# A change to a kernel

A Trainium2 kernel in raw Bass. Each change is traced through the code before it is run; then its result is given, and at the end why.

## The inputs

From the reference program:

~~~python
D_MODEL = 1024
BATCH = 1
SEQ = 512
DEPTH = 2
N_MEM = 256
NORM_EPS = 1e-6
ROPE_THETA = 500000.0
HEAD_DIM = 64
ROT_DIM = HEAD_DIM // 4
BLOCK = 128
LRU_WIDTH = D_MODEL
LRU_HEADS = 4
LRU_HEAD_DIM = LRU_WIDTH // LRU_HEADS
CONV_WIDTH = 4
LRU_C = 8.0
B_HEADS = 8
B_WIDTH = B_HEADS * HEAD_DIM
DILATED_PATTERN = ((128, 1), (512, 4), (2048, 16))
C_HEADS = 16
C_KV_HEADS = 2
C_WINDOW = 128
C_Q_WIDTH = C_HEADS * HEAD_DIM
C_KV_WIDTH = C_KV_HEADS * HEAD_DIM
C_QKV = C_Q_WIDTH + 2 * C_KV_WIDTH
XA_HEADS = 4
XA_HEAD_DIM = 128
XA_WIDTH = XA_HEADS * XA_HEAD_DIM
D_FF = -(-8 * D_MODEL // (3 * 256)) * 256
AB_IN = 2 * LRU_WIDTH + 3 * B_WIDTH
AB_SPLITS = (LRU_WIDTH, 2 * LRU_WIDTH, 2 * LRU_WIDTH + B_WIDTH, 2 * LRU_WIDTH + 2 * B_WIDTH)
AB_OUT = LRU_WIDTH + B_WIDTH
N_EVEN = (DEPTH + 1) // 2
N_ODD = DEPTH // 2
NEG = -1e30
kernel_name = "hybrid_rglru_dilated_swa_sink_block"
~~~

The reference program's inputs, by name, type and shape:

~~~text
x: float32 [1, 512, 1024]
mem: float32 [1, 256, 1024]
mix_norm: float32 [2, 1024]
ab_w_in: float32 [1, 1024, 3584]
lru_conv_w: float32 [1, 4, 1024]
lru_conv_b: float32 [1, 1024]
lru_wa: float32 [1, 4, 256, 256]
lru_ba: float32 [1, 4, 256]
lru_wx: float32 [1, 4, 256, 256]
lru_bx: float32 [1, 4, 256]
lru_lambda: float32 [1, 1024]
ab_w_out: float32 [1, 1536, 1024]
c_w_qkv: float32 [1, 1024, 1280]
c_b_qkv: float32 [1, 1280]
c_sinks: float32 [1, 16]
c_w_out: float32 [1, 1024, 1024]
c_b_out: float32 [1, 1024]
xa_norm: float32 [2, 1024]
xa_mem_norm: float32 [2, 1024]
xa_wq: float32 [2, 1024, 512]
xa_wkv: float32 [2, 1024, 1024]
xa_wo: float32 [2, 512, 1024]
ffn_norm: float32 [2, 1024]
ffn_w_gate_up: float32 [2, 1024, 5632]
ffn_w_down: float32 [2, 2816, 1024]
final_norm: float32 [1024]
~~~

## The kernel

This version passes the check below. Parts that the changes do not touch are left out, as marked.

~~~python
import concourse.bass as bass
from concourse import mybir
from contextlib import ExitStack
F32 = mybir.dt.float32
F32R = mybir.dt.float32r
ALU = mybir.AluOpType
ACT = mybir.ActivationFunctionType
AX = mybir.AxisListType
P = 128
T = 512
D = 1024
DB = D // P
TB = T // P
M = 256
MB = M // P
LRU_HEADS = 4
B_HEADS = 8
C_HEADS = 16
HD = 64
XH = 4
D_FF = 2816
EPS = 1e-6
LRU_C = 8.0
CONV = 4
NEG = -1e30
BANK = 512
SLOTS = 4
CHUNK = (12, 10)
STAGES = [("in_x", 2, 4), ("in_q", 1, 4), ("gates", 4, 1), ("in_k", 1, 4),
          ("in_v", 1, 4), ("mixer", 2, 6), ("out0", 2, 6)]
for _l in (0, 1):
    if _l:
        STAGES += [("qkv_q0", 1, 4), ("qkv_kv", 1, 2), ("window", 2, 4), ("out1", 2, 4)]
    STAGES += [(f"xq{_l}", 1, 4), (f"xattn{_l}", 2, 2), (f"xo{_l}", 2, 2),
               (f"up{_l}0", CHUNK[0] // 2, 4), (f"down{_l}0", 2, CHUNK[0] // 2),
               (f"up{_l}1", CHUNK[1] // 2, 4), (f"down{_l}1", 2, CHUNK[1] // 2)]
GROUP0, UNIT0, GROUPS = {}, {}, {}
_g = _u = 0
for _n, _ng, _nu in STAGES:
    GROUP0[_n], UNIT0[_n], GROUPS[_n] = _g, _u, _ng
    _g += _ng
    _u += _ng * _nu
UNITS = _u
LAST_BY_TOKEN = 3
OUT0_ROWS = (4, 0, 1, 2, 3, 5)
STEPS, Y_UNITS = 12, 8
PAIRS, Q_UNITS = C_HEADS // 2, 4
PACKS = ((0, 1, 2, 8), (3, 4, 5), (6, 7))
PACK0 = 64
SPREAD1 = (PACK0 + 176, PACK0 + 48, 32)
# ... lines 51 to 56 stand in the diff
                                                ("ba", DB), ("bx", DB), ("lam", DB), ("b_qkv", 10), ("b_out", DB),
                                                ("sinks", C_HEADS), ("eps", 1)]:
    COL[_n] = _c
    _c += _w
NCOL = _c
FIRST_TURN = {2: 2, 4: 3, 6: 4, 7: 5}
WARM = 18
QUARTERS = 4
def split_turns(second, end):
    if end - second == 2:
        return {-1: end, 2: end + 1, 3: end + 2, 5: end + 3, 7: end + 4, DB: end + 6}
    return {-1: second + 3, 0: min(second + 4, end + 2), 1: min(second + 5, end + 2), 2: min(second + 6, end + 2),
            3: end + 2, 5: end + 3, 7: end + 4, DB: end + 6}
def xattn_plan():
    return dict(scores=[(i, 0, M, M * i) for i in range(TB)], reduces=[(0, TB, M)], probs=[(M * i, M) for i in range(TB)],
                turns=[(M * i + P * j, BANK * j + P * i) for j in range(MB) for i in range(TB)],
                t_width=MB * BANK, values=[(j, BANK * j, 0, T, j == 0) for j in range(MB)], width=TB * M)
def window_plan():
    chunks = ((0, 1), (2, 3))
    first = [max(i - 1, 0) for i in range(TB)]
    wide = [P * (i - first[i] + 1) for i in range(TB)]
    start = [sum(wide[:i]) for i in range(TB)]
    blocks = [[(i, j, start[i] + P * (j - first[i])) for i in c for j in range(first[i], i + 1)] for c in chunks]
    return dict(chunks=chunks, first=first, wide=wide, start=start, base=[start[c[0]] for c in chunks], blocks=blocks,
                c_wide=[P * len(b) for b in blocks], width=sum(wide))
def mixer_plan():
    chunks = ((0, 1), (2,), (3,))
    start = [P * i * (i + 1) // 2 for i in range(TB)]
    blocks = [[(i, j, start[i] + P * j) for i in c for j in range(i + 1)] for c in chunks]
    return dict(chunks=chunks, start=start, base=[start[c[0]] for c in chunks], blocks=blocks,
                c_wide=[P * len(b) for b in blocks], width=10 * P)
def trunk(nc, x, mem, w_in, w_gates, w_out0, w_qkv, w_out1, xa_wq, xa_wkv, xa_wo, w_gate_up, w_down,
          vectors, gains, mask0, mask1, rope_cos, rope_sin, identity, out):
    ctx = ExitStack()
    with ctx:
        base = 16512
        top = [base]
        def at(name, shape, dt, offset):
            return nc.alloc_sbuf_tensor_at(name, shape, dt, offset=offset)
# ... lines 96 to 105 left out
        z_const = zone(0)
# ... lines 107 to 112 left out
        f_hi = at("f_hi", [P, CHUNK[0], T], F32R, z_fh)
        f_lo = at("f_lo", [P, CHUNK[0], T], F32R, z_fl)
        lru_r = at("lru_r", [P, DB, T], F32, z_fh)
        lru_a = at("lru_a", [P, DB, T], F32, z_fl)
        mem_hi = [at("mem_hi0", [P, DB, M], F32R, z_y), f_hi[:, 8:12, :].rearrange("p a (b n) -> p (a b) n", n=M)]
        mem_lo = [at("mem_lo0", [P, DB, M], F32R, z_y + 8192), f_lo[:, 8:12, :].rearrange("p a (b n) -> p (a b) n", n=M)]
        xc = at("xc", [P, DB, T], F32, z_x)
        q1 = at("q1", [P, DB, T], F32, z_x)
        ff_g = at("ff_g", [P, 2, T], F32, z_y)
        ff_u = at("ff_u", [P, 2, T], F32, z_y + 4096)
        pack = [at(f"pack{i}", [P, T], F32, z_y + 2048 * i) for i in range(2)]
        rope1 = [at(f"rope1_{i}", [P, T], F32, z_y + 4096 + 2048 * i) for i in range(2)]
        mem_x1 = at("mem_x1", [P, DB, M], F32, z_y + 8192)
        mem_x0 = at("mem_x0", [P, DB, M], F32, z_v)
        mem_sq = at("mem_sq", [P, DB, M], F32, z_y + 8192)
        q0 = at("q0", [P, 4, T], F32, z_q)
        qx_hi, qx_lo = at("qx_hi", [P, 4, T], F32R, z_v), at("qx_lo", [P, 4, T], F32R, z_q)
        mk_hi, mk_lo = at("mk_hi", [P, XH, M], F32R, z_k), at("mk_lo", [P, XH, M], F32R, z_mk)
        mv_hi, mv_lo = at("mv_hi", [P, MB, 512], F32R, z_k + 4096), at("mv_lo", [P, MB, 512], F32R, z_mv)
        xpad = [at(f"xpad{i}", [P, T + CONV], F32, z_k + 2080 * i) for i in range(2)]
        k0 = at("k0", [P, 4, T], F32, z_k)
        k1 = at("k1", [P, 2, T], F32, z_k)
        m1 = at("m1", [P, 2 * TB * P], F32, z_k + 4096)
        rope0 = [at(f"rope0_{i}", [P, T], F32, z_fh + 2048 * (8 + i)) for i in range(2)]
        pack0 = [at(f"pack0_{i}", [P, T], F32, o) for i, o in enumerate((z_fh + 2048 * 11, z_fl + 2048 * 8))]
        m0 = at("m0", [P, TB * P], F32, z_fl + 2048 * 11)
        v0 = at("v0", [P, TB, 512], F32, z_v)
        k1_in = at("k1_in", [P, T], F32, z_v)
        v1_t = at("v1_t", [P, T], F32, z_v + 2048)
        v1 = at("v1", [P, TB, P], F32, z_v + 4096)
        mk = at("mk", [P, XH, M], F32, z_mk)
        mv = at("mv", [P, MB, 512], F32, z_mv)
        gate_i = at("gate_i", [P, 2, T], F32, z_mk)
        lru_d = at("lru_d", [P, 4, T], F32, z_mk)
        y_in = at("y_in", [P, 2, T], F32, z_mv)
        gain = at("gain", [P, D], F32, z_x + 8192)
        row_sq = at("row_sq", [P, 2 * TB, BANK], F32, z_zh)
        y_out = at("y_out", [P, TB, D], F32, z_zl)
        sq = at("sq", [P, 2, T], F32, z_const)
# ... lines 152 to 158 stand in the diff
        neg_sinks = at("neg_sinks", [P, C_HEADS], F32, z_small + 32)
        root = at("root", [P, 1], F32, z_small + 4640)
        stat = at("stat", [P, 3, 6, TB], F32, z_small + 256)
        cos_t = at("cos_t", [P, T], F32, z_small + 544)
        sin_t = at("sin_t", [P, T], F32, z_small + 2592)
        rms_tok = at("rms_tok", [P, 2 * TB], F32, z_small + 4672)
# ... lines 165 to 170 stand in the diff
        def bank(group, m):
            return (group % 2) * 4 + m
        def sem(name):
            return ctx.enter_context(nc.semaphore(name))
        def v(name, m=0, n=1):
            return vec[:, COL[name] + m:COL[name] + m + n]
        s_ident, s_vec, s_rope, s_mask = [sem(n) for n in ("s_ident", "s_vec", "s_rope", "s_mask")]
        s_x = [sem(f"s_x_quarter{i}") for i in range(QUARTERS)]
        s_mem = sem("s_mem")
        s_raw = [sem(f"s_raw{i}") for i in range(SLOTS)]
        s_begun = sem("s_weight_begun")
        s_hi = sem("s_weight_hi")
        s_lo = sem("s_weight_lo")
        s_used = sem("s_weight_used")
        s_free = [sem("s_banks_free0"), sem("s_banks_free1")]
        s_done = {n: sem(f"s_done_{n}") for n, _, _ in STAGES if n[:2] not in ("up", "do") and "attn" not in n and n not in ("mixer", "window")}
        s_done |= {n: sem(f"s_done_{n}") for n in ("down00", "down01", "down10")}
        s_ff = sem("s_ff_tiles")
        s_ff_gate, s_ff_silu, s_ff_up = sem("s_ff_gate"), sem("s_ff_silu"), sem("s_ff_up")
        s_ff_prod, s_ff_hi, s_ff_lo = sem("s_ff_prod"), sem("s_ff_hi"), sem("s_ff_lo")
# ... lines 191 to 196 stand in the diff
        s_rms = sem("s_rms")
        s_tok_sum, s_tok_rms, s_tok = sem("s_token_sum"), sem("s_token_rms"), sem("s_token_rstd")
        s_qk = sem("s_qk_scaled")
        s_rstd = sem("s_rstd")
        s_dve, s_act = sem("s_dve_chain"), sem("s_act_chain")
        s_const = sem("s_const")
        s_xp, s_c0, s_xc = sem("s_x_scaled"), sem("s_conv_first"), sem("s_conv")
        s_xch, s_xcl = sem("s_conv_hi"), sem("s_conv_lo")
        s_y_done, s_y, s_yg = sem("s_y_done"), sem("s_y_scaled"), sem("s_gelu")
        s_sp_e, s_sp = sem("s_exp_lambda"), sem("s_softplus")
        s_gate, s_gx = sem("s_gate_i"), sem("s_gated_input")
        s_at, s_lq, s_ls = sem("s_decay"), sem("s_one_minus_a2"), sem("s_input_scale")
        s_rec, s_rech, s_recl = sem("s_rec"), sem("s_rec_hi"), sem("s_rec_lo")
        s_v0 = sem("s_v0")
        s_qkv1, s_qkv1b, s_q1_done = sem("s_qkv1"), sem("s_qkv1_biased"), sem("s_q1_done")
        s_pack, s_spread = [sem(f"s_pack{i}") for i in range(3)], [sem(f"s_spread{i}") for i in range(3)]
        s_rot = sem("s_packs_rotated")
        s_v1p, s_v1 = sem("s_v1_turned"), sem("s_v1")
        s_ms, s_mem_sum = sem("s_mem_rms"), sem("s_mem_sum")
        s_mh, s_ml = sem("s_mem_hi"), sem("s_mem_lo")
        s_xh, s_xl = sem("s_cross_hi"), sem("s_cross_lo")
        s_pth = sem("s_prob_turned_hi")
        s_rows, s_fin_o = [sem("s_rows_left"), sem("s_rows_right")], [sem("s_final_left"), sem("s_final_right")]
        s_gained, s_mean = sem("s_left_gained"), sem("s_left_mean")
        s_out = sem("s_out")
        ATTN = {}
        for name in ("xattn0", "xattn1"):
            a = dict(name=name, heads=XH, **xattn_plan())
            a["bank"] = lambda i, g=GROUP0[name]: (i + 4 * (g % 2)) % 8
            a["o_banks"] = [a["bank"](i) for i in (6, 7)]
            a["prob"] = [at(f"prob_{name}{i}", [P, a["width"]], F32, z_zh + 4 * a["width"] * i) for i in range(3)]
            z_turned = z_zh + 12 * a["width"]
            homes = [z_turned, z_turned + 8 * a["t_width"], z_x]
            a["prob_th"] = [at(f"prob_th_{name}{i}", [P, a["t_width"]], F32R, o) for i, o in enumerate(homes)]
            a["prob_tl"] = [at(f"prob_tl_{name}{i}", [P, a["t_width"]], F32R, o + 4 * a["t_width"]) for i, o in enumerate(homes)]
            assert z_turned + 16 * a["t_width"] <= z_raw
            for s in ("scores", "max", "read", "exp", "rden", "prob", "turned", "pt", "head", "o_hi", "o_lo",
                      "filler", "filled"):
# ... lines 235 to 242 left out
        mx["prob"] = [at(f"prob_mixer{n}", [P, mx["width"]], F32, o)
                      for n, o in enumerate(early + early[:2] + [z_zh + 4 * wide, z_zh + 5 * wide])]
        early = [z_fl + wide, z_fl + 2 * wide]
        mx["prob_t"] = [at(f"prob_t_mixer{n}", [P, mx["width"]], F32, o)
                        for n, o in enumerate(early + early + [z_zh + wide * i for i in range(4)])]
# ... lines 248 to 269 left out
        wn["prob"] = [at(f"prob_window{n}", [P, wn["width"]], F32, o) for n, o in enumerate(homes)]
# ... lines 271 to 293 left out
        def _(sp):
# ... lines 295 to 331 left out
            def keys_rest():
                sp.wait_ge(s_qkv1b, 5)
                for e, r in enumerate((slice(0, HD - ROT), slice(HD + ROT, P))):
                    for half, to in enumerate((slice(0, HD - ROT), slice(HD + ROT, P))):
# ... lines 336 to 404 left out
        def _(pool):
            def normalise(a, n):
                pool.wait_ge(a["s_rden"], n + 1)
                for i, (c, w) in enumerate(a["probs"]):
# ... lines 409 to 489 left out
        def _(pe):
# ... lines 491 to 497 left out
            def group(g_static, g, u0_static, u0, units, rhs, done, n=T, before=None, hook=None, first=0, last=None,
                      attention_told=False, only=False, hook_at=None):
                for j in range(first, units if last is None else last):
# ... lines 501 to 507 left out
                    half = (u0_static + j) % SLOTS
                    for x_, (m, kk) in enumerate(order):
                        k = 2 * j + kk
                        if before and m == 0:
                            before(k)
                        if hook and (j, x_) == (hook_at or (min(2, units - 1), 4)):
                            hook()
                        hi, lo = rhs(k)
                        ins = product(ps[:, bank(g_static, m), 0:n], half, kk, P * m, P * (m + 1), hi, lo,
                                      k == 0, k == 2 * units - 1, x_ == 0 and not (attention_told and j == 0))
                        if j == units - 1 and kk == 1:
                            ins.then_inc(done, 1)
            def stage(name, units, rhs, done, ready=None, norm=None, first=0):
                g0, u0, ng = GROUP0[name], UNIT0[name], GROUPS[name]
                hook = (lambda: (memory_sum if norm == "mem" else norm_sum)(norm, g0 + 1)) if norm else None
                group(g0, g0, u0, u0, units, rhs, done, before=ready, hook=hook, first=first, only=ng == 1,
                      hook_at={"mix0": (3, 2), "mem": (3, 4)}.get(norm))
                if norm == "mem":
                    pe.wait_ge(s_ms, 7)
                elif norm and ng > 1:
                    pe.wait_ge(s_rms, NORM[norm] + 1)
                if norm == "mix0":
                    pe.wait_ge(s_tok_rms, 1)
                rest, at_g, at_u = ng - 1, g0 + 1, u0 + units
                def body(i):
                    for s in range(2):
                        group(at_g + s, at_g + s + 2 * i, at_u + units * s, at_u + units * s + 2 * units * i,
                              units, rhs, done)
                if 2 * units % SLOTS == 0:
                    if rest // 2:
                        loop(pe, rest // 2, body)
                    if rest % 2:
                        group(at_g + rest - 1, at_g + rest - 1, at_u + units * (rest - 1),
                              at_u + units * (rest - 1), units, rhs, done)
                else:
                    for s in range(rest):
                        group(at_g + s, at_g + s, at_u + units * s, at_u + units * s, units, rhs, done)
            def ahead(name, units, rhs, done, ready, told=True):
                g0, u0 = GROUP0[name], UNIT0[name]
# ... lines 547 to 553 stand in the diff
                    for t in range(TB):
                        ins = pe.matmul(ps[:, bank(g, 2), t:t + 1], acc[:, t * P:(t + 1) * P], ones[:, 0:1],
                                        start=True, stop=True)
                    ins.then_inc(s_tok_sum, 1)
                if norm[:2] == "xa":
                    for t in range(TB):
# ... lines 560 to 565 stand in the diff
                pe.wait_ge(s_ms, 5)
                pe.wait_ge(s_free[g % 2], free_needed(g))
                pe.matmul(ps[:, bank(g, 2), 0:M], ones[:], mem_rstd[:], start=True, stop=True)
                for t in range(MB):
                    ins = pe.matmul(ps[:, bank(g, 3), t:t + 1], mem_rstd[:, t * P:(t + 1) * P], ones[:, 0:1],
                                    start=True, stop=True)
                ins.then_inc(s_mem_sum, 1)
            def z(k):
                return z_hi[:, k, :], z_lo[:, k, :]
            def f(k):
                return f_hi[:, k, :], f_lo[:, k, :]
            def z_ready(norm):
                return lambda k: pe.wait_ge(s_zl, NORM[norm] * DB + k + 1)
            def attention(a, l, fill, next_unit):
                g = GROUP0[a["name"]]
                pe.wait_ge(s_free[g % 2], free_needed(g))
                def scores(n):
                    if n == 0:
                        pe.wait_ge(s_xl, 8 * l + 2)
                    pe.wait_ge(s_xl, 8 * l + 2 + n + 1)
                    if n >= 2:
                        pe.wait_ge(a["s_read"], n - 1)
                    b0 = BANK * (a["bank"](0) + 2 * (n % 2))
                    for i, k0_, nk, c in a["scores"]:
                        o = flat[:, b0 + c:b0 + c + nk]
                        qh, ql = qx_hi[:, n, i * P:(i + 1) * P], qx_lo[:, n, i * P:(i + 1) * P]
                        kh, kl = mk_hi[:, n, k0_:k0_ + nk], mk_lo[:, n, k0_:k0_ + nk]
                        ins = pe.matmul(o, qh, kh, start=True, stop=False)
                        if n == 0 and i == 0:
                            ins.then_inc(s_used, 1)
                        pe.matmul(o, qh, kl, start=False, stop=False)
                        ins = pe.matmul(o, ql, kh, start=False, stop=True)
                    ins.then_inc(a["s_scores"], 1)
                def turns(n):
                    pe.wait_ge(a["s_prob"], n + 1)
                    if n >= 1:
                        pe.wait_ge(a["s_pt"], 2 * n)
                    t0 = a["bank"](4) * BANK
# ... lines 604 to 675 left out
            pe.wait_ge(s_const, 1)
            def warm(count):
                for _ in range(count):
                    pe.matmul(ps[:, 3, 0:P], ones[:], ones[:], start=True, stop=True)
            warm(WARM)
            stage("in_x", 4, z, s_done["in_x"], ready=z_ready("mix0"), norm="mix0")
            stage("in_q", 4, z, s_done["in_q"], norm="mem")
# ... lines 683 to 687 left out
            def values_by_token():
                g, u0 = GROUP0["in_v"], UNIT0["in_v"]
                pe.wait_ge(s_free[g % 2], free_needed(g))
                for j in range(4):
                    pe.wait_ge(s_lo, u0 + j + 1)
                    slot = (u0 + j) % SLOTS
                    for t in range(TB):
                        o = ps[:, bank(g, t), :]
# ... lines 696 to 722 left out
            def mixer_turns(p, e, c):
# ... lines 724 to 732 left out
                for x_, (i, j, src) in enumerate(mx["blocks"][c]):
# ... lines 734 to 736 left out
            def mixer_values(p):
# ... lines 738 to 742 left out
                for x_, (i, j, src) in enumerate(blocks):
# ... lines 744 to 788 left out
            for l in (0, 1):
                if l:
                    stage("qkv_q0", 4, z, s_done["qkv_q0"], ready=z_ready("mix1"), norm="mix1")
                    pe.wait_ge(s_rms, NORM["mix1"] + 1)
                    g, u0 = GROUP0["qkv_kv"], UNIT0["qkv_kv"]
                    pe.wait_ge(s_free[g % 2], free_needed(g))
                    for j in range(2):
                        pe.wait_ge(s_lo, u0 + j + 1)
                        half = (u0 + j) % SLOTS
                        for m in range(2):
                            for q_ in range(4):
                                k = 4 * j + q_
                                c0 = 256 * (q_ // 2) + P * m
                                ins = product(ps[:, bank(g, m), :], half, q_ % 2, c0, c0 + P, *z(k), k == 0, k == DB - 1,
# ... lines 803 to 821 left out
                    def window_turns(p, e, c):
# ... lines 823 to 830 left out
                        for x_, (i, j, src) in enumerate(wn["blocks"][c]):
# ... lines 832 to 834 left out
                    def window_values(p):
# ... lines 836 to 840 left out
                        for x_, (i, j, src) in enumerate(blocks):
# ... lines 842 to 939 left out
                stage(f"xq{l}", 4, z, s_done[f"xq{l}"], ready=z_ready(f"xa{l}"), norm=f"xa{l}")
# ... lines 941 to 944 left out
                for c in range(2):
                    stage(f"up{l}{c}", 4, z, s_ff, ready=z_ready(f"ffn{l}") if c == 0 else None,
                          norm=f"ffn{l}" if c == 0 else None)
# ... lines 948 to 952 left out
            def turn_residual(half):
                pe.wait_ge(s_free[(last_g + half) % 2], free_needed(last_g + half))
                for t in range(TB):
                    for m in range(4):
                        pe.matmul(ps[:, bank(last_g + half, t), P * m:P * (m + 1)], h[:, 4 * half + m, P * t:P * (t + 1)],
                                  ident[:], start=m == 0, stop=False, is_transpose=True, skip_group_check=True)
            def rows_of_unit(half, j, t):
                u = last_u + last_units * half + j
                o = ps[:, bank(last_g + half, t), :]
# ... lines 962 to 987 left out
        def _(dve):
# ... lines 989 to 991 left out
            def low_part(u, u_static):
                slot = u_static % SLOTS
                dve.wait_ge(s_hi, u + 1)
                dve.tensor_tensor(w_lo[:, slot], raw[:, slot], w_hi[:, slot].bitcast(F32), ALU.subtract).then_inc(s_lo, 1)
            def low_to(u1):
                for u in range(told[0], min(u1, UNITS)):
                    low_part(u, u)
                told[0] = max(told[0], min(u1, UNITS))
            def residual(norm, done, bias=None, group0=0, norm_next=True, units=()):
                turn = split_turns(*units) if done else {}
                def low(m):
                    dve.wait_ge(s_zh, NORM[norm] * DB + m + 1)
                    dve.scalar_tensor_tensor(z_lo[:, m, :], h[:, m, :], v(f"g_{norm}", m), z_hi[:, m, :].bitcast(F32),
                                             ALU.mult, ALU.subtract).then_inc(s_zl, 1)
                    dve.wait_ge(s_sq, NORM[norm] * DB + m + 1)
                    if m == 0:
                        ins = dve.tensor_copy(acc[:], sq[:, 0, :])
                    else:
                        ins = dve.tensor_tensor(acc[:], acc[:], sq[:, m % 2, :], ALU.add)
                    if m == DB - 1:
                        ins.then_inc(s_acc, 1)
                    else:
                        link(ins)
                if done:
                    low_to(turn[-1])
                for m in range(DB if done else 0):
                    dve.wait_ge(done, m + 1)
                    b = bank(group0 + m // 4, m % 4)
                    if bias:
                        ins = dve.scalar_tensor_tensor(h[:, m, :], ps[:, b, :], v(bias, m), h[:, m, :], ALU.add, ALU.add)
                    else:
                        ins = dve.tensor_tensor(h[:, m, :], ps[:, b, :], h[:, m, :], ALU.add)
                    link(ins)
                    dve.nop().then_inc(s_free[b // 4], 1)
                    if norm_next:
                        dve.nop().then_inc(s_h, 1)
                        if m:
                            low(m - 1)
                    low_to(turn.get(m, 0))
                if norm_next:
                    for m in range(DB - 1 if done else 0, DB):
# ... lines 1033 to 1038 stand in the diff
                dve.wait_ge(s_rms, NORM[norm] + 1)
                if norm[:2] == "xa":
                    link(dve.reciprocal(rms_q[:, TB:], rms_q[:, TB:]))
                    dve.tensor_scalar(rms_q[:, 0:TB], rms_q[:, TB:], P ** -0.5, None, ALU.mult).then_inc(s_rstd, 1)
                else:
                    dve.reciprocal(rstd[:], sq[:, 0, :]).then_inc(s_rstd, 1)
                dve.wait_ge(s_rstd, NORM[norm] + 1)
            def scaled(dst, g, m, done, count, free=1):
                dve.wait_ge(done, count)
                b = bank(g, m)
                link(dve.tensor_tensor(dst, ps[:, b, :], rstd[:], ALU.mult))
                dve.nop().then_inc(s_free[b // 4], free)
            def rotate(rows, tmp, tiles):
                r = slice(0, 32 * tiles)
                swap = list(range(8, 16)) + list(range(8)) + list(range(24, 32)) + list(range(16, 24))
                link(dve.stream_shuffle(tmp[0][r, :], rows[r, :], swap))
                dve.tensor_tensor(tmp[1][r, :], rows[r, :], cos_t[r, :], ALU.mult)
                link(dve.tensor_tensor(tmp[0][r, :], tmp[0][r, :], sin_t[r, :], ALU.mult))
                dve.tensor_tensor(rows[r, :], tmp[1][r, :], tmp[0][r, :], ALU.add).then_inc(s_rot, 1)
            def memory_squares():
                dve.wait_ge(s_ms, 4)
                for n in (4, 2):
                    link(dve.tensor_tensor(mem_sq[:, 0:n, :], mem_sq[:, 0:n, :], mem_sq[:, n:2 * n, :], ALU.add))
                dve.tensor_tensor(mem_rstd[:], mem_sq[:, 0, :], mem_sq[:, 1, :], ALU.add).then_inc(s_ms, 1)
            def memory_one_over_rms():
                dve.wait_ge(s_ms, 7)
                link(dve.reciprocal(mem_rstd[:], mem_rstd[:]))
                link(dve.reciprocal(small[:, 0:2], small[:, 2:4]))
            def memory_low(l, tiles=range(DB)):
                for m in tiles:
                    dve.wait_ge(s_mh, DB * l + m + 1)
                    dve.scalar_tensor_tensor(mem_lo[l][:, m, :], (mem_x0, mem_x1)[l][:, m, :], v(f"g_mem{l}", m),
                                             mem_hi[l][:, m, :].bitcast(F32), ALU.mult, ALU.subtract).then_inc(s_ml, 1)
            def keys_scaled(a):
                for n in range(XH):
                    dve.wait_ge(a["s_filler"], n // 2 + 1)
                    dve.tensor_tensor(mk[:, n, :], ps[:, a["k_banks"][n // 2], (n % 2) * M:(n % 2 + 1) * M], mem_rstd[:],
                                      ALU.mult).then_inc(a["s_filled"], 1)
            def keys_low(l):
                for b in range(2):
                    dve.wait_ge(s_xh, 8 * l + b + 1)
                    dve.tensor_tensor(mk_lo[:, 2 * b:2 * b + 2, :], mk[:, 2 * b:2 * b + 2, :],
                                      mk_hi[:, 2 * b:2 * b + 2, :].bitcast(F32), ALU.subtract).then_inc(s_xl, 1)
            def values_low(a, l, t):
                dve.wait_ge(s_xh, 8 * l + 6 + t + 1)
                dve.scalar_tensor_tensor(mv_lo[:, t, :], ps[:, a["o_banks"][t], :], small[:, t:t + 1],
                                         mv_hi[:, t, :].bitcast(F32), ALU.mult, ALU.subtract).then_inc(s_xl, 1)
            def query_low(l, t):
                g = GROUP0[f"xq{l}"]
                dve.wait_ge(s_xh, 8 * l + 2 + t + 1)
                dve.tensor_tensor(qx_lo[:, t, :], ps[:, bank(g, t), :], qx_hi[:, t, :].bitcast(F32), ALU.subtract).then_inc(s_xl, 1)
            def output(a, tile, k):
                dve.wait_ge(a["s_o_hi"], tile + 1)
                dve.tensor_tensor(f_lo[:, k, :], ps[:, a["o_banks"][tile % 2], :], f_hi[:, k, :].bitcast(F32),
                                  ALU.subtract).then_inc(a["s_o_lo"], 1)
            def attention(a, l):
                u0 = UNIT0[a["name"]]
                def maxima(n):
                    st = stat[:, n % 3]
                    dve.wait_ge(a["s_scores"], n + 1)
                    s0 = BANK * (a["bank"](0) + 2 * (n % 2))
# ... lines 1100 to 1105 left out
                    dve.wait_ge(a["s_exp"], n + 1)
                    dve.reciprocal(st[:, 4, 0:TB], st[:, 2, 0:TB]).then_inc(a["s_rden"], 1)
                def turned(n):
                    if n >= 3:
                        dve.wait_ge(a["s_head"], n - 2)
                    for half in range(2):
                        dve.wait_ge(s_pth, 2 * XH * l + 2 * n + half + 1)
                        c, t0 = slice(BANK * half, BANK * (half + 1)), (a["bank"](4) + half) * BANK
                        dve.tensor_tensor(a["prob_tl"][n % 3][:, c], flat[:, t0:t0 + BANK],
                                          a["prob_th"][n % 3][:, c].bitcast(F32), ALU.subtract).then_inc(a["s_pt"], 1)
                keys_low(l)
                for t in range(4):
                    query_low(l, t)
                dve.wait_ge(s_xl, 8 * l + 6)
                dve.nop().then_inc(s_free[GROUP0[f"xq{l}"] % 2], 4)
                maxima(0)
                maxima(1)
                low_to(u0 + 3)
                denominator(0)
                denominator(1)
                maxima(2)
                low_to(u0 + 4)
                maxima(3)
                turned(0)
                denominator(2)
                low_to(u0 + 5)
                turned(1)
                denominator(3)
                values_low(a, l, 0)
                values_low(a, l, 1)
                turned(2)
                output(a, 0, 0)
                low_to(u0 + 6)
                output(a, 1, 1)
                turned(3)
                low_to(u0 + 7)
                output(a, 2, 2)
                low_to(u0 + 8)
# ... lines 1144 to 1150 stand in the diff
            lam, S = v("lam", 0, DB), [small[:, 8 * i:8 * i + 8] for i in range(8)]
            link(dve.scalar_tensor_tensor(S[1], lam, -1.0, lam, ALU.mult, ALU.max))
            link(dve.tensor_scalar(S[1], S[1], -1.0, None, ALU.mult))
            dve.nop().then_inc(s_sp_e, 1)
            low_to(1)
            residual("mix0", None)
            memory_squares()
            one_over_rms("mix0")
            dve.wait_ge(s_tok_rms, 1)
            dve.reciprocal(rms_tok[:, TB:], rms_tok[:, 0:TB]).then_inc(s_tok, 1)
            def conv(m):
                dve.wait_ge(s_c0, m + 1)
                for tap in range(1, CONV):
                    ins = dve.scalar_tensor_tensor(xc[:, m, :], xpad[m % 2][:, tap:tap + T],
                                                   v("conv_w", tap * DB + m), xc[:, m, :], ALU.mult, ALU.add)
                    if tap < CONV - 1:
                        link(ins)
                ins.then_inc(s_xc, 1)
            def conv_low(m):
                dve.wait_ge(s_xch, m + 1)
                dve.tensor_tensor(f_lo[:, m, :], xc[:, m, :], f_hi[:, m, :].bitcast(F32), ALU.subtract).then_inc(s_xcl, 1)
            for m0_ in (0, 4):
                for i in range(6):
                    m = m0_ + i
                    if i < 4:
                        if m >= 2:
                            dve.wait_ge(s_xc, m - 1)
                        scaled(xpad[m % 2][:, CONV - 1:CONV - 1 + T], GROUP0["in_x"] + m // 4, m % 4, s_done["in_x"], m + 1)
                        dve.nop().then_inc(s_xp, 1)
                    if 1 <= i <= 4:
                        conv(m - 1)
                    if i >= 2:
                        conv_low(m - 2)
                    low_to(UNIT0["in_x"] + m0_ + {0: 7, 2: 8, 4: 9, 5: 10}.get(i, 0))
            def qk_scaled(x_, name):
                for t in range(4):
                    scaled(x_[:, t, :], GROUP0[name], t, s_done[name], t + 1)
                    dve.nop().then_inc(s_qk, 1)
# ... lines 1189 to 1235 left out
            def rec_low(m):
                dve.wait_ge(s_rech, m + 1)
                dve.tensor_tensor(f_lo[:, m, :], xc[:, m, :], f_hi[:, m, :].bitcast(F32), ALU.subtract).then_inc(s_recl, 1)
# ... lines 1239 to 1316 left out
            for l in (0, 1):
                if l:
                    one_over_rms("mix1")
# ... lines 1320 to 1449 left out
                for c in range(2):
# ... lines 1451 to 1454 left out
                    def ff_group(i, s, g_static):
# ... lines 1456 to 1473 left out
                        for p in range(2):
                            tile = bass.ds(4 * i + (2 * s + p), 1)
                            dve.wait_ge(s_ff_hi, 2 * n + p + 1)
                            dve.tensor_tensor(f_lo[:, tile, :], ff_u[:, p:p + 1, :], f_hi[:, tile, :].bitcast(F32),
                                              ALU.subtract).then_inc(s_ff_lo, 1)
# ... lines 1479 to 1485 left out
                    loop(dve, groups // 2, body)
                    if groups % 2:
                        ff_group(groups // 2, 0, g0)
                    down0 = UNIT0[f"down{l}{c}"]
                    told[0] = down0 + 6
                    if (l, c) != (1, 1):
                        residual("mix1", s_done[f"down{l}{c}"], group0=GROUP0[f"down{l}{c}"], norm_next=c == 1,
                                 units=(down0 + CHUNK[c] // 2, down0 + CHUNK[c]))
            last_g, last_u = GROUP0["down11"], UNIT0["down11"]
            low_to(last_u + 7)
            dve.wait_ge(s_vec, 32)
            for t in range(TB):
                dve.wait_ge(s_sq, len(NORMS) * DB + t + 1)
                dve.tensor_tensor(y_out[:, t, 0:BANK], ps[:, bank(last_g, t), :], gain[:, 0:BANK], ALU.mult).then_inc(s_gained, 1)
            low_to(last_u + 8)
            dve.tensor_scalar(small[:, 8:12], small[:, 0:4], 1.0 / D, EPS, ALU.mult, ALU.add).then_inc(s_mean, 1)
            low_to(last_u + 10)
            for t in range(TB):
                dve.wait_ge(s_rms, len(NORMS) + t + 1)
                dve.reciprocal(small[:, 16 + t:17 + t], small[:, 12 + t:13 + t]).then_inc(s_rstd, 1)
                dve.wait_ge(s_rstd, len(NORMS) + t + 1)
                dve.scalar_tensor_tensor(y_out[:, t, BANK:], ps[:, bank(last_g + 1, t), :], small[:, 16 + t:17 + t],
                                         gain[:, BANK:], ALU.mult, ALU.mult).then_inc(s_fin_o[1], 1)
        @block.scalar
        def _(act):
            def residual(norm):
                def high(dst, m):
                    act.activation(dst[:, m, :], h[:, m, :], ACT.Identity, scale=v(f"g_{norm}", m)).then_inc(s_zh, 1)
                if norm != "mix0":
                    act.activation(root[:], v("eps"), ACT.Sqrt)
                for m in range(DB):
                    if norm == "mix0":
                        act.wait_ge(s_x[m // 2], 16)
                    else:
                        act.wait_ge(s_h, (NORM[norm] - 1) * DB + m + 1)
                    high(z_hi, m)
                    if m >= 2:
                        act.wait_ge(s_zl, NORM[norm] * DB + m)
# ... lines 1524 to 1529 stand in the diff
                    act.activation(rms_tok[:, 0:TB], ps[:, bank(GROUP0["in_x"] + 1, 2), 0:TB], ACT.Sqrt, bias=v("eps"),
                                   scale=1.0 / D).then_inc(s_tok_rms, 1)
                if norm[:2] == "xa":
                    act.activation(rms_q[:, TB:], ps[:, rms_bank[norm], 0:TB], ACT.Sqrt, bias=v("eps"),
                                   scale=1.0 / D).then_inc(s_rms, 1)
                    return
                act.activation(sq[:, 0, :], ps[:, rms_bank[norm], :], ACT.Sqrt, bias=v("eps"),
                               scale=1.0 / D).then_inc(s_rms, 1)
            rms_bank = {"mix0": bank(GROUP0["in_x"] + 1, 3), "mix1": bank(GROUP0["qkv_q0"] + 1, 3)}
            for l in (0, 1):
                rms_bank[f"xa{l}"] = bank(GROUP0[f"xq{l}"] + 1, 3)
                rms_bank[f"ffn{l}"] = bank(GROUP0[f"up{l}0"] + 1, 3)
            def memory_squares():
                act.wait_ge(s_mem, 16)
                for b in range(4):
                    act.activation(mem_sq[:, 2 * b:2 * b + 2, :].rearrange("p a n -> p (a n)"),
                                   mem_x0[:, 2 * b:2 * b + 2, :].rearrange("p a n -> p (a n)"), ACT.Square).then_inc(s_ms, 1)
            def memory_root():
                act.wait_ge(s_mem_sum, 1)
                b = bank(GROUP0["gates"], 2)
                act.activation(mem_rstd[:], ps[:, b, 0:M], ACT.Sqrt, bias=v("eps"), scale=1.0 / D).then_inc(s_ms, 1)
                act.activation(small[:, 2:4], ps[:, b + 1, 0:MB], ACT.Sqrt, bias=v("eps"), scale=1.0 / D).then_inc(s_ms, 1)
            def memory_high(l):
                act.wait_ge(s_mem, 16 * (l + 1))
                for m in range(DB):
                    act.activation(mem_hi[l][:, m, :], (mem_x0, mem_x1)[l][:, m, :], ACT.Identity,
                                   scale=v(f"g_mem{l}", m)).then_inc(s_mh, 1)
            def output(a, tile, k):
                act.wait_ge(a["s_head"], tile + 1)
                act.activation(f_hi[:, k, :], ps[:, a["o_banks"][tile % 2], :], ACT.Copy).then_inc(a["s_o_hi"], 1)
            def attention(a, l):
                def exps(n):
                    st = stat[:, n % 3]
                    act.wait_ge(a["s_max"], n + 1)
                    if n >= 3:
                        act.wait_ge(a["s_turned"], n - 2)
                    s0 = BANK * (a["bank"](0) + 2 * (n % 2))
                    for i, (c, w) in enumerate(a["probs"]):
                        ins = act.activation(a["prob"][n % 3][:, c:c + w], flat[:, s0 + c:s0 + c + w], ACT.Exp,
# ... lines 1569 to 1572 left out
                def turned(n):
# ... lines 1574 to 1576 left out
                    for half in range(2):
                        t0 = (a["bank"](4) + half) * BANK
                        act.activation(a["prob_th"][n % 3][:, BANK * half:BANK * (half + 1)], flat[:, t0:t0 + BANK],
                                       ACT.Copy).then_inc(s_pth, 1)
                def values_high(t):
                    act.wait_ge(a["s_filler"], t + 1)
                    act.activation(mv_hi[:, t, :], ps[:, a["o_banks"][t], :], ACT.Copy, scale=small[:, t:t + 1]).then_inc(s_xh, 1)
                act.activation(root[:], v("eps"), ACT.Exp)
                act.wait_ge((mx, wn)[l]["s_filled"], XH)
                for b in range(2):
                    act.activation(mk_hi[:, 2 * b:2 * b + 2, :].rearrange("p a n -> p (a n)"),
                                   mk[:, 2 * b:2 * b + 2, :].rearrange("p a n -> p (a n)"), ACT.Copy).then_inc(s_xh, 1)
                name, g = f"xq{l}", GROUP0[f"xq{l}"]
                for t in range(4):
                    act.wait_ge(s_done[name], t + 1)
                    act.activation(qx_hi[:, t, :], ps[:, bank(g, t), :], ACT.Copy).then_inc(s_xh, 1)
# ... lines 1593 to 1609 left out
            act.wait_ge(s_const, 1)
            act.activation(root[:], ones[:, 0:1], ACT.Sqrt)
# ... lines 1612 to 1614 left out
            for m0_ in (0, 4):
                for i in range(5):
# ... lines 1617 to 1621 left out
                    if i >= 1:
                        act.wait_ge(s_xc, m)
                        act.activation(f_hi[:, m - 1, :], xc[:, m - 1, :], ACT.Copy).then_inc(s_xch, 1)
# ... lines 1625 to 1636 left out
            for hd in range(LRU_HEADS):
                g = GROUP0["gates"] + hd
                act.wait_ge(s_done["gates"], 4 * (hd + 1))
                for p in range(2):
                    m = 2 * hd + p
                    act.activation(lru_r[:, m, :], ps[:, bank(g, p), :], ACT.Sigmoid, bias=v("ba", m)).then_inc(s_act, 1)
                    if m >= 2:
                        act.wait_ge(s_gx, m - 1)
                    act.activation(gate_i[:, p, :], ps[:, bank(g, 2 + p), :], ACT.Sigmoid, bias=v("bx", m)).then_inc(s_gate, 1)
# ... lines 1646 to 1663 left out
            for t in range(TB):
                act.wait_ge(s_done["in_v"], t + 1)
                act.activation(v0[:, t, :], ps[:, bank(g_v, t), :], ACT.Copy,
# ... lines 1667 to 1672 left out
            def rec_high(m):
                act.wait_ge(s_rec, m + 1)
                act.activation(f_hi[:, m, :], xc[:, m, :], ACT.Copy).then_inc(s_rech, 1)
# ... lines 1676 to 1684 left out
            def mixer_copied(p, e, c):
# ... lines 1686 to 1692 left out
                act.activation(mx["prob_t"][n][:, c0:c0 + w], ps[:, mx["t_banks"][(3 * n + c) % 2], 0:w],
                               ACT.Copy).then_inc(mx["s_pt_act"], 1)
# ... lines 1695 to 1710 left out
            for l in (0, 1):
                if l:
# ... lines 1713 to 1742 left out
                    def window_copied(p, e):
# ... lines 1744 to 1748 left out
                        act.activation(wn["prob_t"][n][:, c0:c0 + w], ps[:, wn["t_banks"][1], 0:w],
                                       ACT.Copy).then_inc(wn["s_pt_act"], 1)
# ... lines 1751 to 1766 left out
                    act.activation(v1[:, :, :].rearrange("p a n -> p (a n)"), ps[:, wn["t_banks"][0], :],
                                   ACT.Copy).then_inc(s_v1, 1)
# ... lines 1769 to 1817 left out
                for c in range(2):
                    n0 = (D_FF // P * l + sum(CHUNK[:c])) // 2
                    def ff_group(i, s):
# ... lines 1821 to 1824 left out
                        for p in range(2):
                            act.wait_ge(s_ff_prod, 2 * n + p + 1)
                            act.activation(f_hi[:, bass.ds(4 * i + (2 * s + p), 1), :], ff_u[:, p:p + 1, :],
                                           ACT.Copy).then_inc(s_ff_hi, 1)
# ... lines 1829 to 1835 left out
                if l == 0:
                    residual("mix1")
            last_g = GROUP0["down11"]
            def row_squares(half, t):
                act.wait_ge(s_rows[half], t + 1)
                n = TB * half + t
                act.activation(row_sq[:, n, :], ps[:, bank(last_g + half, t), :], ACT.Square,
# ... lines 1843 to 1847 left out
            for t in range(TB):
# ... lines 1849 to 1854 left out
                act.activation(y_out[:, t, 0:BANK], y_out[:, t, 0:BANK], ACT.Copy,
# ... lines 1856 to 1909 left out
~~~

## The check

Each version is built for the chip and then run in the instruction-level simulator with its race detector on. The run must end, and the outputs must be finite and agree with the reference within bounds. A version can fail by a data race, a semaphore race, a deadlock, NaN or inf, wrong values, a read of memory that it has not written, or a refusal by the build. The simulator fills memory that was never written with NaN and refuses most reads of bytes that still belong to an earlier tile.

## Change 1, to the kernel above

~~~diff
--- before.py
+++ after.py
@@ -51,6 +51,7 @@
 ROT = HD // 4
 NORMS = ("mix0", "xa0", "ffn0", "mix1", "xa1", "ffn1")
 NORM = {n: i for i, n in enumerate(NORMS)}
+SPLIT = {n: i for i, n in enumerate(("ffn0", "mix1", "ffn1"))}
 COL = {}
 _c = 0
 for _n, _w in [(f"g_{n}", DB) for n in NORMS] + [("g_mem0", DB), ("g_mem1", DB), ("conv_w", CONV * DB), ("conv_b", DB),
@@ -152,7 +153,8 @@
         acc = at("acc", [P, T], F32, z_const + 4096)
         rstd = at("rstd", [P, T], F32, z_const + 6144)
         ident = at("ident", [P, P], F32, z_const + 8192)
-        ones = at("ones", [P, P], F32, z_const + 8704)
+        ones_r = at("ones_r", [P, P], F32R, z_const + 8704)
+        ones = ones_r[:].bitcast(F32)
         vec = at("vec", [P, NCOL], F32, z_const + 9216)
         z_small = z_const + 9216 + (4 * NCOL + 31) // 32 * 32
         small = at("small", [P, 8 * 8], F32, z_small)
@@ -165,6 +167,7 @@
         stat0 = at("stat0", [P, 3, 5, 2 * TB], F32, z_small + 4704)
         mem_rstd = at("mem_rstd", [P, M], F32, z_small + 5184)
         rms_q = at("rms_q", [P, 2 * TB], F32, z_small + 6208)
+        acc_hi, acc_lo = at("acc_hi", [P, T], F32R, z_const + 6144), at("acc_lo", [P, T], F32R, z_const + 4096)
         assert z_small + 6240 <= nc.sbuf_usable_end, (z_small + 6240, nc.sbuf_usable_end)
         ps = ctx.enter_context(nc.psum_tensor("ps", [P, 8, BANK], F32))
         flat = ps[:, :, :].rearrange("p b n -> p (b n)")
@@ -191,6 +194,7 @@
         s_h = sem("s_h")
         s_sq = sem("s_sq")
         s_acc = sem("s_acc")
+        s_ach, s_acl = sem("s_acc_hi"), sem("s_acc_lo")
         s_zh = sem("s_z_hi")
         s_zl = sem("s_z_lo")
         s_sum = sem("s_sum")
@@ -547,7 +551,10 @@
                 return lambda j: group(g0, g0, u0, u0, units, rhs, done, before=ready, first=j, last=j + 1,
                                        attention_told=told)
             def norm_sum(norm, g):
-                pe.wait_ge(s_acc, NORM[norm] + 1)
+                if norm in SPLIT:
+                    pe.wait_ge(s_acl, SPLIT[norm] + 1)
+                else:
+                    pe.wait_ge(s_acc, NORM[norm] + 1)
                 if g >= 2:
                     pe.wait_ge(s_free[g % 2], free_needed(g))
                 if norm == "mix0":
@@ -560,6 +567,10 @@
                         ins = pe.matmul(ps[:, bank(g, 3), t:t + 1], acc[:, t * P:(t + 1) * P], ones[:, 0:1],
                                         start=True, stop=True)
                     ins.then_inc(s_sum, 1)
+                    return
+                if norm in SPLIT:
+                    pe.matmul(ps[:, bank(g, 3), :], ones_r[:], acc_hi[:], start=True, stop=False)
+                    pe.matmul(ps[:, bank(g, 3), :], ones_r[:], acc_lo[:], start=False, stop=True).then_inc(s_sum, 1)
                     return
                 pe.matmul(ps[:, bank(g, 3), :], ones[:], acc[:], start=True, stop=True).then_inc(s_sum, 1)
             def memory_sum(norm, g):
@@ -1033,6 +1044,9 @@
                         low(m)
                         if not done:
                             low_to(FIRST_TURN.get(m, 0))
+                if norm in SPLIT:
+                    dve.wait_ge(s_ach, SPLIT[norm] + 1)
+                    dve.tensor_tensor(acc_lo[:], acc[:], acc_hi[:].bitcast(F32), ALU.subtract).then_inc(s_acl, 1)
                 if done:
                     low_to(turn[DB])
             def one_over_rms(norm):
@@ -1144,7 +1158,7 @@
                 output(a, 3, 3)
                 dve.wait_ge(a["s_o_lo"], XH)
                 dve.nop().then_inc(s_free[(GROUP0[a["name"]] + 1) % 2], 4)
-            dve.memset(ones[:], 1.0).then_inc(s_const, 1)
+            dve.memset(ones, 1.0).then_inc(s_const, 1)
             for b in range(2):
                 link(dve.memset(xpad[b][:, 0:CONV - 1], 0.0))
             dve.wait_ge(s_vec, 16)
@@ -1524,6 +1538,9 @@
                     act.activation(sq[:, m % 2, :], h[:, m, :], ACT.Square).then_inc(s_sq, 1)
                 if norm == "mix0":
                     memory_squares()
+                if norm in SPLIT:
+                    act.wait_ge(s_acc, NORM[norm] + 1)
+                    act.activation(acc_hi[:], acc[:], ACT.Copy).then_inc(s_ach, 1)
                 act.wait_ge(s_sum, NORM[norm] + 1)
                 if norm == "mix0":
                     act.wait_ge(s_tok_sum, 1)
~~~

### Trace

1. The diff, hunk by hunk.
 - `SPLIT` maps ffn0→0, mix1→1, ffn1→2.
 - `ones_r` is an F32R tensor on the old `ones` bytes (z_const + 8704), and `ones` becomes its F32 view.
 - `acc_hi` is placed at z_const + 6144 and `acc_lo` at z_const + 4096, both [P, T] F32R.
 - New semaphores `s_ach` and `s_acl`.
 - PE `norm_sum` waits on `s_acl` for split norms, and on `s_acc` otherwise.
 - PE uses two F32R matmuls into `bank(g, 3)` for split norms, and the last one increments `s_sum`.
 - DVE `residual` gains a wait on `s_ach`, then a subtract into `acc_lo` that increments `s_acl`.
 - The memset is written on `ones` without the slice.
 - ACT `residual` gains a wait on `s_acc`, then a copy into `acc_hi` that increments `s_ach`.

2. Placement in bytes. `acc` is 512 × 4 = 2048 bytes at z_const + 4096, so `acc_lo` covers exactly `acc`. `rstd` is the next 2048 bytes at z_const + 6144, so `acc_hi` covers exactly `rstd`. `ident` begins at z_const + 8192, which is where `acc_hi` ends. The assert on `z_small + 6240` is unchanged and no space grows.

3. `ones`. Every printed use is `ones[:]` or `ones[:, 0:1]`, and slicing an access pattern is as good as slicing a tensor. The value 1.0 is written by `dve.memset(ones, 1.0).then_inc(s_const, 1)`, and PE runs `pe.wait_ge(s_const, 1)` before its first matmul. The bytes therefore exist before they are read as F32R, and 1.0 loses nothing to a narrower mantissa. Whether the builder objects to F32R bytes written through an F32 view is something the Trainium skill does not say. No printed line shows such an objection.

4. Does `acc_hi` overwrite an `rstd` that is still wanted? For ffn0, the ACT copy waits for `s_acc` ≥ NORM 2 + 1 = 3, which DVE's last accumulation in that residual raises. The printed readers of the mix0 `rstd` are DVE `scaled` calls, each linked, and they come earlier on the same queue. The new `rstd` is written in `one_over_rms` after `dve.wait_ge(s_rms, NORM[norm] + 1)`. That wait follows ACT's root, which follows `s_sum`, which the second matmul raises, so PE has finished reading `acc_hi`. Some users of `rstd` may sit in omitted lines, and those are not judged here.

5. Is the in-place subtract sound? `acc_lo` has the same dtype width and the same access pattern as `acc`, so each element is replaced by its own result. The skill's page on VectorE performance modes warns about partly overlapping operands under the two-port modes. Here the overlap is exact, and `tensor_tensor` has no two-port mode. The earlier write of `acc` is ordered through `s_acc`, the ACT copy and `s_ach`. Both inputs start at partition 0, so the different-quadrant hazard does not arise.

6. First trip, the ffn0 norm. DVE runs its eight `low` calls, and the last raises `s_acc` to 3. ACT has finished its eight tiles, passes `act.wait_ge(s_acc, 3)`, copies, and sets `s_ach` to 1. DVE waits for `SPLIT["ffn0"] + 1` = 1, subtracts, and sets `s_acl` to 1. PE waits for `s_acl` ≥ 1, and `s_sum` goes to 3. ACT's `act.wait_ge(s_sum, 3)` follows its own copy, so the order around this ring is copy, subtract, matmul, root. This norm completes.

7. The matmul pair: `start=True, stop=False` with hi, then `start=False, stop=True` with lo, both covering the same 512 columns of one bank. The first clears and overwrites, the second adds. The `g >= 2` wait on `s_free` precedes them as before, so the bank is no less guarded.

8. Which DVE calls reach the new block? The code is `if norm in SPLIT:` at the indentation of `if norm_next:`, outside it. The question is whether any call passes a split norm without making a new norm. After each feed-forward chunk stands `if (l, c) != (1, 1): residual("mix1", s_done[f"down{l}{c}"], ..., norm_next=c == 1, ...)`. For (l, c) = (0, 0) that is `residual("mix1", s_done["down00"], norm_next=False)`. "mix1" is in `SPLIT`, so the block runs there too.

9. The values at (0, 0). DVE adds eight tiles of down00 into `h`. With `norm_next` false it skips `dve.nop().then_inc(s_h, 1)` and every `low`. It then executes `dve.wait_ge(s_ach, SPLIT["mix1"] + 1)`, a wait for 2. Only ffn0 has passed, so `s_ach` is 1. The only increment of `s_ach` is the ACT copy in `residual`, and the second one belongs to ACT's `residual("mix1")`.

10. Can ACT reach that second increment? ACT issues `residual("mix1")` after both chunks of layer 0. The chunk (0, 1) `ff_group` on ACT waits on `s_ff_prod`, whose products come from a DVE group that is queued behind the blocked wait. Even past that, `act.wait_ge(s_h, (NORM[norm] - 1) * DB + m + 1)` needs 2 × 8 + 1 = 17. xa0 and ffn0 give 16, and the next increments come from the DVE residual of (0, 1). After that, `act.wait_ge(s_acc, 4)` needs the eight `low` calls of that same later residual. All of these sit behind the blocked DVE instruction.

11. Could another producer release it? `s_ach` appears only in its declaration, this wait and the ACT copy, and a decreasing or alternative setter is not printed. The skill's hang page lists an unsatisfiable set of semaphore waits as a kernel-level cause, and this is one. PE then stalls too: chunk 1's up groups need their banks and weight low parts from DVE.

12. The remaining places, briefly. Had (0, 0) passed, the same call at (1, 0) would wait for `s_ach` ≥ 2, already met at 3. It would then subtract once more into `acc_lo` and add an extra count to `s_acl`. At (0, 1) the block belongs, because `norm_next` is true there. `xa` and mix0 are outside `SPLIT` and keep `s_acc`. None of these is met before step 9.

13. Weighing. The DVE wait in `residual` at down00 is certain on every schedule: it needs an ACT increment that itself depends on later DVE work. The F32R view of `ones` is only a possible objection by the builder, with no printed line to support it. The aliasing of `rstd` and `acc` closes for the printed readers. The forecast is that the run stops in layer 0, after the first feed-forward chunk, with DVE waiting for `s_ach` to reach 2.

Verdict before the run: it deadlocks (chance of passing: 3 in 100).

### Result

The version deadlocked.

~~~text
DeadlockException: Deadlock detected!
simulate(): machine quiescent with 44 timeline(s) still parked — deadlock:
  core 0 I-10271: parked on SemWait { wait: SyncWait { sync_type: semaphore, id: 136, ant_name: Some("s_ff_gate"), wait_mode: sem_ge_reg, wait_value: None, wait_reg: Some("Activation_tmp_10268") }, receive_overhead_ns: 8 }
  core 0 I-10966: parked on SemWait { wait: SyncWait { sync_type: semaphore, id: 116, ant_name: Some("s_weight_used"), wait_mode: sem_ge_reg, wait_value: None, wait_reg: Some("SP_tmp_464") }, receive_overhead_ns: 0 }
  core 0 I-3999: parked on SemWait { wait: SyncWait { sync_type: semaphore, id: 115, ant_name: Some("s_weight_lo"), wait_mode: sem_ge_reg, wait_value: None, wait_reg: Some("PE_tmp_3996") }, receive_overhead_ns: 29 }
  core 0 I-4012: parked on DeviceAcqui
~~~

## Trying a fix

Step 9 found this fault. The parked waits on s_weight_lo and s_ff_gate fit a DVE stopped there; their values are registers and the message is cut before any s_ach entry. The new block needs norm_next, as the ACT copy has, which also covers down10.

~~~diff
--- before.py
+++ after.py
@@ -1045,5 +1045,5 @@
                         if not done:
                             low_to(FIRST_TURN.get(m, 0))
-                if norm in SPLIT:
+                if norm in SPLIT and norm_next:
                     dve.wait_ge(s_ach, SPLIT[norm] + 1)
                     dve.tensor_tensor(acc_lo[:], acc[:], acc_hi[:].bitcast(F32), ALU.subtract).then_inc(s_acl, 1)
~~~

The calls for down00 and down10 now skip the block, so DVE makes three subtracts, for ffn0, mix1 and ffn1, matching three ACT copies and the PE waits for 1, 2 and 3. Space is unchanged. The remaining risk is a hidden reader of rstd in the left-out feed-forward lines, racing with the copy into acc_hi from mix1 on; DVE readers queued before s_acc are likely safe. Chance of passing: 88 in 100.

The patched version passed the check.

The run confirms that the pairing of copy, subtract and matmul completes for ffn0, mix1 and ffn1, and shows no race over `rstd`; no chip ran the patched version. The patch cures the fault and gives up neither an overlap nor a part of the change; it covers down10 as well. The cause's "as the ACT copy has" is false: ACT's `residual(norm)` has no `norm_next`, and is simply not called for down00.

## Why change 1 failed

The deciding rule is from the code: a wait may not need an increment that itself depends on later work of the waiting queue. Before the change, a call with `norm_next` false held no wait on an increment of ACT's `residual`, so a residual without a norm needed no such call beside it. The hang page of the Trainium skill lists unsatisfiable waits as a cause of hangs on the chip, so a chip would hang as well (not run).

The trace in hindsight. The forecast was right, by the true cause; steps 8 to 10 decided it, and their counts recount correctly. One false wording is in step 3: "Every printed use is `ones[:]` or `ones[:, 0:1]`"; the memset takes bare `ones`, as that step itself quotes. Another is in step 12: "None of these is met before step 9" does not hold for mix0, whose printed call `residual("mix0", None)` runs before the layer loop; it skips the block, so nothing follows from it. Step 3's doubt about the F32 view is settled for the builder, since the patched version keeps it. The `acc`/`rstd` aliasing, whose unseen users step 4 set aside, also passed the simulator.

To carry over. When a handshake is added to a helper that is called with a flag that skips its main work, evaluate every call's flags and compare each wait's count with the increments that the partner engine can make without any later work of the waiting queue.
